# A change to a kernel

A Trainium2 kernel in raw Bass. Each change is traced through the code before it is run; then its result is given, and at the end why.

## The inputs

From the reference program:

~~~python
D_MODEL = 1024
BATCH = 1
SEQ = 1024
DEPTH = 2
DEC_BATCH = 8
DEC_SEQ = 4
PAST_LEN = 8192
PAGE_SIZE = 128
A_HEADS = 8
A_HEAD_DIM = 64
IDX_HEADS = 8
IDX_DIM = 64
TOPK_MAX = 256
IDX_Q_BLOCK = 64
ROPE_THETA = 10000.0
B_HEADS = 4
B_KEY_DIM = 128
B_VAL_DIM = 128
GLR_CHUNK = 16
POOL_WINDOWS = (2, 4, 8, 16)
POOL_GROUP = D_MODEL // len(POOL_WINDOWS)
POOL_BUF = max(POOL_WINDOWS) - 1
D_FF = -(-8 * D_MODEL // (3 * 256)) * 256
PLE_DIM = 256
RMS_EPS = 1e-6
N_AB_LAYERS = (DEPTH + 1) // 2
N_C_LAYERS = DEPTH // 2
A_Q = A_HEADS * A_HEAD_DIM
IDX_Q = IDX_HEADS * IDX_DIM
B_K = B_HEADS * B_KEY_DIM
B_V = B_HEADS * B_VAL_DIM
IN_SIZES = (A_Q, A_Q, A_Q, IDX_Q, IDX_DIM, IDX_HEADS, B_K, B_K, B_V, B_V)
IN_COLS = sum(IN_SIZES)
IN_OFFSETS = tuple(sum(IN_SIZES[:n]) for n in range(1, len(IN_SIZES)))
MIX_WIDTH = A_Q + B_V
kernel_name = 'hybrid_dsa_hgrn2_pool_decode_step'
~~~

The reference program's inputs, by name, type and shape:

~~~text
x_prompt: float32 [1, 1024, 1024]
x_sample: float32 [8, 4, 1024]
cache_k: float32 [1, 640, 128, 8, 64]
cache_v: float32 [1, 640, 128, 8, 64]
cache_kidx: float32 [1, 640, 128, 64]
state_glr: float32 [1, 8, 4, 128, 128]
state_pool: float32 [1, 8, 15, 1024]
page_table: int32 [8, 64]
p_prompt: float32 [2, 1, 1024, 256]
p_sample: float32 [2, 8, 4, 256]
mix_norm: float32 [2, 1024]
w_in: float32 [1, 1024, 4168]
w_out: float32 [1, 1024, 1024]
lb_logits: float32 [2, 512]
glr_norm: float32 [1, 128]
pool_w: float32 [1, 4, 256, 256]
pool_scale: float32 [1, 1024]
ffn_norm: float32 [2, 1024]
w_up: float32 [2, 1024, 5632]
w_down: float32 [2, 2816, 1024]
ple_norm: float32 [2, 1024]
w_ple_gate: float32 [2, 1024, 1024]
w_ple: float32 [2, 256, 1024]
final_norm: float32 [1024]
~~~

## The kernel

This version passes the check below. Parts that the changes do not touch are left out, as marked.

~~~python
from contextlib import ExitStack
import itertools
import math
import numpy as np
import concourse.bass as bass
from concourse import mybir
F32, F32R, I32, U32, U8 = mybir.dt.float32, mybir.dt.float32r, mybir.dt.int32, mybir.dt.uint32, mybir.dt.uint8
ALU, ACT, AX = mybir.AluOpType, mybir.ActivationFunctionType, mybir.AxisListType
P = 128
D = 1024
SEQ = 1024
BD, TD = 8, 4
NS = BD * TD
R = SEQ + NS
PAGE, NPAGES = 128, 64
PAST = PAGE * NPAGES
H, DH = 8, 64
# ... lines 18 to 21 left out
POOL_BUF = 15
WINDOWS = (2, 4, 8, 16)
EPS = 1e-6
KD = D // P
KF = FF // P
NT = SEQ // P
G, GC = 3, R // 3
COL = dict(aq=0, ak=512, av=1024, iq=1536, ik=2048, bq=2120, bf=2632, bi=3144, bg=3656)
IK_COLS = DH + H
QUARTER = PAST // 4
# ... lines 32 to 38 left out
def constants():
    half = DH // 2
    inv = (10000.0 ** (-np.arange(half) / half)).astype(np.float32)
# ... lines 42 to 70 left out
class Program:
# ... lines 72 to 79 left out
    def sb(self, ctx, name, shape, dt=F32):
        return ctx.enter_context(self.nc.sbuf_tensor(self.numbered(name), shape, dt))
    def sems(self, ctx, *names):
        sems = [self.nc.alloc_semaphore(self.numbered("s_" + n)) for n in names]
        self.in_use += sems
        ctx.callback(self.clear_sems)
        return sems
# ... lines 87 to 100 left out
def bank_cols(ps, b, n=G):
    return ps[:, b:b + n, 0:GC]
def grouped(ap):
    return ap.rearrange("p (g n) -> p g n", g=G)
def load_constants(k, ctx, block):
    io = k.io
    rows = k.sb(ctx, "vec_rows", [9 * KD, P])
    landed, turned = k.sems(ctx, "landed", "turned")
# ... lines 109 to 129 left out
    k.mix_w = [k.vec[:, i * KD:(i + 1) * KD] for i in range(2)]
    k.ffn_w = [k.vec[:, (2 + i) * KD:(3 + i) * KD] for i in range(2)]
    k.ple_w = [k.vec[:, (4 + i) * KD:(5 + i) * KD] for i in range(2)]
    k.pool_s = k.vec[:, 7 * KD:8 * KD]
    k.lb_logit = [k.vec[:, 8 * KD + i * BH:8 * KD + (i + 1) * BH] for i in range(2)]
class Norm:
    def __init__(self, k, ctx, hT, weight, square=None, total=None):
        self.k, self.hT, self.weight = k, hT, weight
        self.square = k.sb(ctx, "norm_square", [P, 2, R]) if square is None else square
        self.total = k.sb(ctx, "norm_total", [P, R])[:] if total is None else total
        self.squared, self.summed, self.ssq, self.rooted, self.normed = k.sems(
            ctx, "norm_squared", "norm_summed", "norm_ssq", "norm_rooted", "normed")
    def scalar(self, act):
        k = self.k
        for d in range(KD):
            if d >= 2:
                act.wait_ge(self.summed, max(1, d - 2))
            act.activation(self.square[:, d % 2, :], k.xT[:, d, :], ACT.Square).then_inc(self.squared, 1)
        for g in range(G):
            act.wait_ge(self.ssq, g + 1)
            act.activation(self.square[:, 0, g * GC:(g + 1) * GC], k.ps[:, g, 0:GC], ACT.Sqrt,
                           bias=k.eps[:, 0:1], scale=1.0 / D).then_inc(self.rooted, 1)
    def tensor(self, pe):
        k = self.k
        pe.wait_ge(self.summed, KD - 1)
        for g in range(G):
            pe.matmul(k.ps[:, g, 0:GC], k.ones[:], self.total[:, g * GC:(g + 1) * GC],
                      start=True, stop=True).then_inc(self.ssq, 1)
    def sum_up(self, dve):
        k, total = self.k, self.total
        for d in range(1, KD):
            dve.wait_ge(self.squared, d + 1)
            first = self.square[:, 0, :] if d == 1 else total
            dve.tensor_tensor(total, first, self.square[:, d % 2, :], ALU.add).then_inc(self.summed, 1)
            dve.drain()
        for g in range(G):
            dve.wait_ge(self.rooted, g + 1)
            dve.reciprocal(total[:, g * GC:(g + 1) * GC], self.square[:, 0, g * GC:(g + 1) * GC])
        dve.drain()
    def vector(self, dve):
        k, total = self.k, self.total
        self.sum_up(dve)
        for d in range(KD):
            dve.scalar_tensor_tensor(self.hT[:, d, :], k.xT[:, d, :], self.weight[:, d:d + 1], total,
                                     ALU.mult, ALU.mult).then_inc(self.normed, 1)
class SummedNorm(Norm):
    def scalar(self, act):
        k = self.k
        for g in range(G):
            act.wait_ge(self.ssq, g + 1)
            act.activation(self.square[:, 0, g * GC:(g + 1) * GC], k.ps[:, g, 0:GC], ACT.Sqrt,
                           bias=k.eps[:, 0:1], scale=1.0 / D).then_inc(self.rooted, 1)
    def tensor(self, pe):
        k = self.k
        for g in range(G):
            pe.matmul(k.ps[:, g, 0:GC], k.ones[:], self.total[:, g * GC:(g + 1) * GC],
                      start=True, stop=True).then_inc(self.ssq, 1)
    def sum_up(self, dve):
        for g in range(G):
            dve.wait_ge(self.rooted, g + 1)
            dve.reciprocal(self.total[:, g * GC:(g + 1) * GC], self.square[:, 0, g * GC:(g + 1) * GC])
        dve.drain()
def project_rows(k, ctx, block, chunks, scores=False, moves=None):
    io, ps, hT = k.io, k.ps, k.hT
# ... lines 194 to 199 left out
    RAW = 3
# ... lines 201 to 226 left out
    w_landed = k.sem_ring(ctx, "w_landed", 2)
    stored = k.sem_ring(ctx, "rows_stored", RAW)
    projected, taken, roped, turned, copied = k.sems(ctx, "projected", "taken", "roped", "turned", "copied")
# ... lines 230 to 298 left out
    def _(act):
        def take(j):
# ... lines 301 to 308 left out
            src, dst = ps[0:n, j % 4, 0:width[c]], raw[0:n, j % RAW, 0:width[c]]
# ... lines 310 to 312 left out
        def copy_turned(j):
# ... lines 314 to 316 left out
            src = ps[:, 4 + t % 4, :].rearrange("p (i n) -> p i n", n=P)
# ... lines 318 to 332 left out
    def _(pool):
        for j, (c, r) in enumerate(jobs):
# ... lines 335 to 343 left out
            if t >= RAW:
                pool.wait_ge(turned, t - RAW + 1)
# ... lines 346 to 358 left out
def lower_bound(k, ctx, block):
    t = k.sb(ctx, "lb_terms", [P, 5, BH])
    lb_ready, exped = k.sems(ctx, "lb_ready", "exped")
# ... lines 362 to 387 left out
class PromptScores:
    def __init__(self, k, ctx):
# ... lines 390 to 393 left out
        self.scored, self.rectified, self.weighted, self.summed, self.limited = k.sems(
            ctx, "scored", "rectified", "weighted", "summed", "limited")
    def tensor(self, pe, u):
        k, (i, h) = self.k, self.steps[u]
        w, row = (i + 1) * P, (h % 2) * DH
        if u >= 2:
            pe.wait_ge(self.rectified, u - 1)
        for a in range(0, w, 512):
            n = min(512, w - a)
            m = pe.matmul(k.ps[:, 4 + 2 * (u % 2) + a // 512, 0:n], k.iqT[row:row + DH, h // 2, i * P:(i + 1) * P],
                          k.ikT[row:row + DH, a:a + n], start=True, stop=True)
        m.then_inc(self.scored, 1)
    def scalar(self, act, u):
        k, (i, h) = self.k, self.steps[u]
        w, b = (i + 1) * P, 4 + 2 * (u % 2)
        relu = self.relu[:, u % 2, 0:w]
        act.wait_ge(self.scored, u + 1)
        if u >= 2:
            act.wait_ge(self.summed, u - 1)
        act.activation(relu, k.ps[:, b:b + 2, :].rearrange("p b n -> p (b n)")[:, 0:w], ACT.Relu).then_inc(self.rectified, 1)
        act.drain()
        act.activation(mask_of(k, i) if h == 0 else relu, relu, ACT.Copy, scale=k.iw[:, i, h:h + 1]).then_inc(self.weighted, 1)
# ... lines 416 to 485 left out
def mix_prompt(k, ctx, block):
    io, ps, mixT = k.io, k.ps, k.hT
# ... lines 488 to 490 left out
    SCORE, TURNED, WEIGHED, PROD, SIDE = 0, 4, 5, 6, 7
# ... lines 492 to 500 left out
    total = k.sb(ctx, "total", [P, 2, H])
    inv = k.sb(ctx, "inv", [P, H])
    invT = k.sb(ctx, "inv_turned", [H, P])
    heads = k.sb(ctx, "head_rows", [H, 4, P])
    v_landed, c_landed, h_landed, l_landed = k.sems(ctx, "v_landed", "c_landed", "h_landed", "l_landed")
    (scored, biased, exped, turned, copied, weighed, att_copied, inverted, inv_turned, inv_copied, spread, mixed) = k.sems(
# ... lines 507 to 529 left out
    const, s0_landed, state_stored = k.sems(ctx, "g_const", "g_s0_landed", "g_state_stored")
    (dif_made, dif_exped, scaled, multiplied, placed, edge_dif, edge_exp, qe_made, ke_turned, ke_copied, out_done,
     update_done, updated, squared, means, rstd_made, gated, out_turned, out_copied, s_update, snew_made,
     qm_made, vm_made, zeroed, out_kept) = k.sems(
# ... lines 534 to 557 left out
    def _(sp):
# ... lines 559 to 580 left out
        for c in range(2, tiles):
            sp.wait_ge(multiplied, nth_product[c - 1, 0])
# ... lines 583 to 585 left out
        sp.wait_ge(turned, turns)
# ... lines 587 to 594 left out
    def _(pe):
# ... lines 596 to 609 left out
        def turn(u, e, a):
# ... lines 611 to 613 left out
            if n:
                pe.wait_ge(copied, n)
            for j in range(4 * a, min(i + 1, 4 * a + 4)):
                m = pe.transpose(ps[:, TURNED, (j % 4) * P:(j % 4 + 1) * P], prob[:, u % 2, e, j * P:(j + 1) * P], k.ident[:])
            m.then_inc(turned, 1)
        def weigh(u):
            i, f = steps[u]
            pe.wait_ge(copied, nth_part(u, 2, 0))
# ... lines 622 to 631 left out
        def turn_inv(i):
            pe.wait_ge(inverted, i + 1)
            pe.wait_ge(updated, i + 1)
            pe.transpose(ps[0:H, SIDE, 0:P], inv[:], k.ident[:]).then_inc(inv_turned, 1)
# ... lines 636 to 641 left out
        def product(c, i):
# ... lines 643 to 655 left out
            m.then_inc(multiplied, 1)
        def turn_ke(c):
# ... lines 658 to 661 left out
            for h in range(BH):
                m = pe.transpose(ps[0:n, SIDE, h * P:(h + 1) * P], ke[:, h, 0:n], k.ident[:])
            m.then_inc(ke_turned, 1)
        def turn_out(c):
# ... lines 666 to 668 left out
            for h in range(BH):
                m = pe.transpose(ps[:, SIDE, h * P:h * P + n], on[0:n, h, :], k.ident[0:n, 0:n])
# ... lines 671 to 746 left out
    def _(dve):
        def bias(u, e):
# ... lines 749 to 752 left out
            if u >= 2:
                dve.wait_ge(turned, nth_part(u - 2, e, parts(u - 2)))
            dve.tensor_tensor_reduce(prob[:, u % 2, e, 0:w], scores(u, e), mask, -scale, -UNSEEN, ALU.add, ALU.min,
                                     top[:, u % 2, e:e + 1]).then_inc(biased, 1)
        def invert(i):
            dve.wait_ge(copied, nth_part((i + 1) * SLOTS - 1, 2, 0))
            if i:
                dve.wait_ge(inv_turned, i)
            dve.reciprocal(inv[:], total[:, i % 2, :]).then_inc(inverted, 1)
        def normalise_att(i):
            dve.wait_ge(spread, i + 1)
            dve.wait_ge(att_copied, i + 1)
            x = mixT[:, 0:4, i * P:(i + 1) * P]
            dve.tensor_tensor(x, x, ps[:, SIDE, :].rearrange("p (f n) -> p f n", f=4), ALU.mult).then_inc(mixed, 1)
        def scale_level(e):
# ... lines 768 to 770 left out
            if e >= 2:
                dve.wait_ge(multiplied, nth_product[levels[e - 2]] + 1)
# ... lines 773 to 786 left out
        def place(c, i):
            n, u = rows_of(c), nth_product[c, i]
            lvl = i if (c, i) in nth_level else LEVELS
            dve.wait_ge(multiplied, u + 1)
# ... lines 791 to 797 left out
            src = ps[0:n, PROD, :].rearrange("p (h t) -> p h t", h=BH)[:, :, 0:n]
            dve.copy_predicated(att[0:n, :, 0:n], level[0:n, lvl, 0:n][:, None, :].broadcast_to([n, BH, n]), src).then_inc(placed, 1)
# ... lines 800 to 806 left out
        def mean(c):
            n = rows_of(c)
            dve.wait_ge(squared, c + 1)
# ... lines 810 to 847 left out
            last = eb[:, h, TD - 1:NS:TD]
            dve.tensor_tensor(snew[:, h % 2], s0[:, :, h, :], last[:, :, None].broadcast_to([P, BD, P]), ALU.mult)
        def update_samples(h):
            dve.drain()
            dve.wait_ge(s_update, h + 1)
            dve.tensor_tensor(snew[:, h % 2], snew[:, h % 2],
                              ps[:, 2 * (h % 2):2 * (h % 2) + 2, :].rearrange("p a (b v) -> p (a b) v", v=P), ALU.add).then_inc(snew_made, 1)
        dve.memset(causal[:, 1, 0:P], 0.0)
        dve.memset(dif[:], 0.0).then_inc(zeroed, 1)
        dve.wait_ge(c_landed, 32)
        dve.drain()
        bias(0, 0)
        bias(0, 1)
        dve.memset(uq[:], 0.0)
        dve.memset(uk[:], 0.0)
        dve.memset(att[:], 0.0)
        dve.memset(state[:], 0.0)
        dve.drain()
        dve.wait_ge(g_landed[0], 48)
        scale_level(0)
        for c in range(tiles):
            for f in range(SLOTS):
# ... lines 870 to 875 stand in the diff
                    place(c, 2 * f)
                if u + 1 < len(steps):
# ... lines 878 to 885 stand in the diff
                        dve.wait_ge(g_landed[following[0] % 2], 48 * (following[0] // 2 + 1))
                    scale_level(nth_level[following])
                if f == 2:
                    edges(c)
                if (c, 2 * f + 1) in nth_product:
                    place(c, 2 * f + 1)
                if c and f == 1:
                    mean(c - 1)
                    invert(c - 1)
                if c and f == 2:
                    normalise(c - 1)
                if c == NT and f == 2:
                    split_queries()
                if c == NT and f == 3:
                    split_values(0)
                    split_values(1)
                    decay_samples(0)
                    decay_samples(1)
        for h in range(BH):
            update_samples(h)
            if h + 2 < BH:
# ... lines 907 to 912 left out
    def _(act):
        def exp(u, e):
# ... lines 915 to 919 left out
            act.activation(prob[:, u % 2, e, 0:w], prob[:, u % 2, e, 0:w], ACT.Exp, bias=top[:, u % 2, e:e + 1], scale=-1.0,
                           accum_out=total[:, i % 2, h:h + 1]).then_inc(exped, 1)
        def copy(u, e, a):
            act.wait_ge(turned, nth_part(u, e, a) + 1)
            if e == 0 and a == 0 and u >= 2:
                act.wait_ge(weighed, u - 1)
            cols = part_cols(u, a)
            act.copy(probT[:, u % 2, e].rearrange("p j n -> p (j n)")[:, cols], ps[:, TURNED, 0:cols.stop - cols.start]
                     ).then_inc(copied, 1)
        def copy_att(i):
            act.wait_ge(weighed, (i + 1) * SLOTS)
            act.copy(mixT[:, 0:4, i * P:(i + 1) * P], ps[:, WEIGHED, :].rearrange("p (f n) -> p f n", f=4)).then_inc(att_copied, 1)
        def copy_inv(i):
# ... lines 933 to 935 left out
            act.copy(invT[:], ps[0:H, SIDE, 0:P]).then_inc(inv_copied, 1)
# ... lines 937 to 948 left out
        def square(c):
# ... lines 950 to 953 left out
            act.activation(osq[0:n], ps[0:n, SIDE, :].rearrange("p (h v) -> p h v", h=BH), ACT.Square).then_inc(squared, 1)
            if c:
                act.wait_ge(out_turned, c)
            act.copy(on[0:n], ps[0:n, SIDE, :].rearrange("p (h v) -> p h v", h=BH)).then_inc(out_kept, 1)
        def copy_ke(c):
# ... lines 959 to 962 left out
            act.copy(ker[0:n], ps[0:n, SIDE, :].rearrange("p (h d) -> p h d", h=BH)).then_inc(ke_copied, 1)
        def copy_out(c):
            n = rows_of(c)
            act.wait_ge(out_turned, c + 1)
            src = ps[:, SIDE, :].rearrange("p (h t) -> p h t", h=BH)
            act.copy(mixT[:, BH:2 * BH, c * P:c * P + n], src[:, :, 0:n]).then_inc(out_copied, 1)
# ... lines 969 to 972 left out
        for c in range(tiles):
            for f in range(SLOTS):
# ... lines 975 to 978 left out
                if pair:
                    copy(u, 0, 0)
# ... lines 981 to 983 left out
                if pair and wide(u):
                    copy(u, 0, 1)
                if c and f == 0:
                    square(c - 1)
                if c and f == 2:
                    copy_inv(c - 1)
                if pair:
                    copy(u, 1, 0)
# ... lines 992 to 999 left out
                if pair and wide(u):
                    copy(u, 1, 1)
# ... lines 1002 to 1007 left out
        square(NT)
        copy_out(NT)
    @block.gpsimd
    def _(pool):
# ... lines 1012 to 1015 left out
        def edge(c):
# ... lines 1017 to 1021 left out
            pool.tensor_tensor(el[:, :, 0:n].rearrange("p h (m w) -> p h m w", w=span),
                               bs[:, :, :, span - 1:span].broadcast_to([P, BH, n // span, span]), bs, ALU.subtract
                               ).then_inc(edge_dif, 1)
        def make_dif(e):
# ... lines 1026 to 1032 left out
            pool.tensor_tensor(d4[:, :, :, 0, :], ref, b4[:, :, :, 0, :], ALU.subtract)
            pool.tensor_tensor(d4[:, :, :, 1, :], b4[:, :, :, 1, :], ref, ALU.subtract).then_inc(dif_made, 1)
# ... lines 1035 to 1040 left out
        for e, (c, i) in enumerate(levels):
# ... lines 1042 to 1053 left out
def score_sample(k, ctx, block):
    io, ps, hT = k.io, k.ps, k.hT
    N = BD * 4
    E16 = PAGE // 8
    order = [NT] + list(range(NT))
    LEAD = 3
    w_iq, w_ik = k.index_weights = index_weights(k)
    room = k.xT[:, 0:4, :].rearrange("p f n -> p (f n)")
    rows = room[:, 0:3 * D].rearrange("p (s n) -> p s n", s=3)
    square = room[:, 3 * D:4 * D]
# ... lines 1064 to 1082 left out
    w_landed = k.sem_ring(ctx, "w_landed", 2)
    sample_table, tables, rooted, x_scaled, x_turned, x_copied = k.sems(
        ctx, "sample_table", "tables", "rooted", "x_scaled", "x_turned", "x_copied")
    projected, taken, roped, iw_taken, iw_stored, index_stored, twice_made, ik_turned, ik_copied = k.sems(
        ctx, "projected", "taken", "roped", "iw_taken", "iw_stored", "index_stored", "twice_made", "ik_turned", "ik_copied")
    g_landed = k.sem_ring(ctx, "keys_landed", 4)
    pt_landed, pages_landed, weights_landed, bias_landed, placed = k.sems(
        ctx, "pt_landed", "pages_landed", "weights_landed", "bias_landed", "placed")
    (indexed, turned, copied, multiplied, weighted, iq_turned, blocks_made, new_scored, new_summed, new_turned,
     new_ready, sc_turned, sc_copied, zeroed, reduced) = k.sems(
        ctx, "indexed", "turned", "copied", "multiplied", "weighted", "iq_turned", "blocks_made", "new_scored",
# ... lines 1094 to 1096 left out
    def _(sp):
        def load_x(t):
            if t >= 3:
                sp.wait_ge(x_turned, t - 2)
            r = order[t]
            sp.dma_start(rows[:, t % 3, :], io["x_prompt"][0, r * P:(r + 1) * P, :]).then_inc(x_landed[t % 3], 16)
        src = io["page_table"].rearrange("b (k i) -> i b k", i=16)
        sp.dma_start(rows[0:NS, 0, :], io["x_sample"].rearrange("b t d -> (b t) d")).then_inc(x_landed[0], 16)
        sp.dma_start(w_iq, w_in[:, :, COL["iq"]:COL["iq"] + 512]).then_inc(w_landed[0], 16)
        sp.dma_start(k.part[:], io["c_part"]).then_inc(pt_landed, 16)
        for s in range(0, 8, 2):
            sp.dma_start(pages[s:P:8, :].rearrange("p (b k) -> p b k", b=BD), src,
                         allow_slow_non_contiguous=True).then_inc(pt_landed, 16)
        table = io["c_rope"].rearrange("t a d -> t (a d)")
        sp.dma_start(w_ik, w_in[:, :, COL["ik"]:COL["ik"] + IK_COLS]).then_inc(w_landed[1], 16)
        sp.dma_start(k.rope[0:NS, NT, :], table[SEQ:R]).then_inc(sample_table, 16)
# ... lines 1113 to 1115 left out
        sp.dma_start(k.rope[:, 0:NT, :], table[0:SEQ].rearrange("(r p) n -> p r n", p=P)).then_inc(tables, 16)
# ... lines 1117 to 1132 left out
    def _(pool):
        view = io["cache_kidx"][0].rearrange("g (s e) d -> (g s) (e d)", s=8)
        def gather(j):
            if j >= 4:
                pool.wait_ge(turned, 2 * (j - 3))
# ... lines 1138 to 1154 left out
        src = io["page_table"].rearrange("b (k i) -> i b k", i=16)
        for s in range(1, 8, 2):
            pool.dma_start(pages[s:P:8, :].rearrange("p (b k) -> p b k", b=BD), src,
# ... lines 1158 to 1167 left out
    def _(pe):
        def turn_x(t):
            r = order[t]
# ... lines 1171 to 1176 left out
            for d in range(KD):
                m = pe.transpose(ps[:, 6 + d // 4, (d % 4) * P:(d % 4) * P + n], rows[0:n, t % 3, d * P:(d + 1) * P], k.ident[0:n, 0:n])
            m.then_inc(x_turned, 1)
        def project(n, w, cols):
            pe.wait_ge(w_landed[n], 16)
# ... lines 1182 to 1184 left out
        def turn(j):
            pe.wait_ge(g_landed[j % 4], 16 * (j // 4 + 1))
            for a in range(2):
                if j >= 2:
                    pe.wait_ge(copied, 2 * j + a - 3)
# ... lines 1190 to 1192 left out
                m.then_inc(turned, 1)
        def multiply(j):
            if j >= 2:
                pe.wait_ge(weighted, j - 1)
            pe.wait_ge(copied, 2 * j + 2)
# ... lines 1198 to 1200 left out
            m.then_inc(multiplied, 1)
# ... lines 1202 to 1211 left out
        pe.transpose(ps[:, 6, 0:NS], rot[:, 512:512 + 2 * DH], k.ident[0:NS, 0:NS]).then_inc(ik_turned, 1)
# ... lines 1213 to 1231 left out
        pe.transpose(ps[0:NS, 7, 0:NS], news[:], k.ident[0:NS, 0:NS]).then_inc(new_turned, 1)
# ... lines 1233 to 1240 left out
    def _(act):
# ... lines 1242 to 1249 left out
        def copy_keys(j):
            for a in range(2):
                act.wait_ge(turned, 2 * j + a + 1)
                if j >= 2 and a == 0:
                    act.wait_ge(multiplied, j - 1)
                act.copy(keysT[:, j % 2, 4 * a:4 * a + 4, :], ps[:, 4 * (j % 2) + a, :].rearrange("p (e n) -> p e n", n=P)).then_inc(copied, 1)
# ... lines 1256 to 1258 left out
        act.copy(raw[:, 0:512], ps[0:NS, 2, :]).then_inc(taken, 1)
        act.wait_ge(projected, 2)
        act.activation(k.iw[0:NS, NT, :], ps[0:NS, 3, DH:IK_COLS], ACT.Copy, scale=float(np.float32(H ** -0.5) * DH ** -0.5)).then_inc(iw_taken, 1)
        act.copy(raw[:, 512:512 + DH], ps[0:NS, 3, 0:DH]).then_inc(taken, 1)
# ... lines 1263 to 1265 left out
        act.copy(k.ikT[:, SEQ:R], ps[:, 6, 0:NS]).then_inc(ik_copied, 1)
# ... lines 1267 to 1272 left out
    def _(dve):
# ... lines 1274 to 1279 left out
        def copy_x(t):
# ... lines 1281 to 1283 left out
            src = ps[:, 6:8, :].rearrange("p b (d n) -> p (b d) n", n=P)
# ... lines 1285 to 1304 left out
        for a in range(2):
            half = slice(a * DH, (a + 1) * DH)
            src = ps[half, 7, 0:H * NS].rearrange("p (h b t) -> p h b t", h=H, b=BD)
# ... lines 1308 to 1317 left out
        for j in range(N):
# ... lines 1319 to 1322 left out
            dve.wait_ge(multiplied, j + 1)
# ... lines 1324 to 1337 left out
        for g in range(4):
            dve.wait_ge(sc_turned, g + 1)
            dst = k.found[:, 0:QUARTER].rearrange("p (n e) -> p e n", e=E16)
            dve.tensor_copy(dst[:, 4 * g:4 * g + 4, :], ps[:, 4 + g % 2, :].rearrange("p (e n) -> p e n", n=P)).then_inc(sc_copied, 1)
def select_sample(k, ctx, block, chunks):
    io, ps = k.io, k.ps
# ... lines 1344 to 1371 left out
    landed, cand_landed, span_landed = k.sems(ctx, "landed", "cand_landed", "span_landed")
    found, counted, placed, folded, new_made, new_turned = k.sems(
# ... lines 1374 to 1391 left out
    project_rows(k, ctx, block, chunks, scores=True, moves={39: gather_candidates, 44: spread_spans})
# ... lines 1393 to 1507 left out
def attend_sample(k, ctx, block):
    io, ps, mixT, hT = k.io, k.ps, k.hT, k.hT
# ... lines 1510 to 1517 left out
    got = k.sb(ctx, "gathered", [P, RING, H * DH])
# ... lines 1519 to 1531 left out
    total = k.sb(ctx, "total", [P, 2, 2])
# ... lines 1533 to 1545 left out
    w_landed, stored_q, stored_k = (k.sem_ring(ctx, n, 2) for n in ("w_landed", "stored_q", "stored_k"))
    const_landed, stored_b = k.sems(ctx, "const_landed", "stored_b")
    multiplied, taken, key_made, log_taken, scanned = k.sems(
# ... lines 1549 to 1801 left out
class SplitWeights:
    def __init__(self, k, ctx, name, tiles):
# ... lines 1804 to 1806 left out
        self.high_made, self.ready = k.sems(ctx, f"{name}_high_made", f"{name}_split_ready")
    def load(self, sp, slot, at, src):
        sp.dma_start(self.raw[:, slot, at:at + src.shape[1], :], src).then_inc(self.landed[slot], 16)
    def high(self, act, slot, landed):
        act.wait_ge(self.landed[slot], landed)
        act.copy(self.ws[:, slot, 0], self.raw[:, slot]).then_inc(self.high_made, 1)
# ... lines 1813 to 1818 left out
def project_out(k, ctx, block):
    io, ps, mixT = k.io, k.ps, k.hT
    w_out = k.io["w_out"][0].rearrange("(k p) n -> p k n", p=P)
    mix = k.sb(ctx, "mix_split", [P, 2, KD, R], F32R)
    square = k.sb(ctx, "out_square", [P, R])
# ... lines 1824 to 1827 left out
    mix_high, mix_even, mix_odd, multiplied, added, squared, summed, prefetched, x_turned, x_copied = k.sems(
# ... lines 1829 to 1831 left out
    def _(sp):
        for s in range(2):
            weights.load(sp, s, 0, w_out[:, :, s * P:(s + 1) * P])
        def load_x(j):
            r, half = x_groups[j]
            n, cols = rows_of(r), slice(half * D // 2, (half + 1) * D // 2)
            src = io["x_prompt"][0, r * P:(r + 1) * P, cols] if r < NT else io["x_sample"].rearrange("b t d -> (b t) d")[:, cols]
            if j >= 4:
                sp.wait_ge(x_turned, j - 3)
            sp.dma_start(x_rows[0:n, j % 4, :], src).then_inc(x_landed[j % 4], 16)
# ... lines 1842 to 1854 left out
    def _(pe):
        def turn_x(j):
            r, half = x_groups[j]
# ... lines 1858 to 1866 left out
        for n in range(KD):
            s = n % 2
            pe.wait_ge(weights.ready, n + 1)
            if n >= 2:
                pe.wait_ge(added, n - 1)
            for d in range(KD):
# ... lines 1873 to 1877 left out
                if d == KD - 1:
                    m.then_inc(multiplied, 1)
# ... lines 1880 to 1882 left out
    def _(act):
        for d in range(KD):
            act.copy(mix[:, 0, d, :], mixT[:, d, :]).then_inc(mix_high, 1)
            if d < 2:
                weights.high(act, d, 16)
        for n in range(KD):
            if n + 2 < KD:
                act.wait_ge(multiplied, n + 1)
                weights.high(act, n % 2, 16 * ((n + 2) // 2 + 1))
            act.wait_ge(added, n + 1)
            if n >= 2:
                act.wait_ge(summed, n - 1)
            act.activation(square[:] if n else k.total[:], k.xT[:, n, :], ACT.Square).then_inc(squared, 1)
# ... lines 1896 to 1908 left out
    def _(dve):
        for d in range(0, KD, 2):
            mix_low(dve, d).then_inc(mix_even, 1)
        def copy_x(j):
            r, half = x_groups[j]
# ... lines 1914 to 1920 left out
        for n in range(KD):
# ... lines 1922 to 1925 left out
            dve.wait_ge(multiplied, n + 1)
            x = grouped(k.xT[:, n, :])
            dve.tensor_tensor(x, x, bank_cols(ps, 4 * (n % 2)), ALU.add).then_inc(added, 1)
            dve.wait_ge(squared, n + 1)
            if n:
                dve.tensor_tensor(k.total[:], k.total[:], square[:], ALU.add).then_inc(summed, 1)
# ... lines 1932 to 1942 left out
def ffn_embedding(k, ctx, block, layer):
    io, ps = k.io, k.ps
# ... lines 1945 to 1957 left out
    weight = (k.ffn_w[layer], k.ple_w[layer])
    landed = k.sem_ring(ctx, "w_landed", 2)
    p_landed = k.sem_ring(ctx, "p_landed", 3)
    (w_high, w_ready, h_high, h_ready, squared, summed, ssq, rooted) = k.sems(
        ctx, "w_high", "w_ready", "h_high", "h_ready", "squared", "summed", "ssq", "rooted")
    (gate_done, gate_taken, silu_done, up_done, hidden_high, hidden_ready, down_done, drained) = k.sems(
        ctx, "gate_done", "gate_taken", "silu_done", "up_done", "hidden_high", "hidden_ready", "down_done", "drained")
    (p_turned, p_high, p_split, ple_gate_done, ple_taken, gated, ple_done, termed, x_made) = k.sems(
# ... lines 1966 to 1975 left out
    def _(sp):
# ... lines 1977 to 1979 left out
        def p_load(r):
            n = rows_of(r)
            src = io["p_prompt"][layer, 0, r * P:(r + 1) * P, :] if r < NT else io["p_sample"][layer].rearrange("b t n -> (b t) n")
            sp.dma_start(rows[0:n, r % 3, :], src).then_inc(p_landed[r % 3], 16)
# ... lines 1984 to 2003 left out
    def _(pe):
# ... lines 2005 to 2019 left out
        def turn_p(r):
# ... lines 2021 to 2024 left out
            for i in range(KP):
                m = pe.transpose(ps[:, 6 + r % 2, i * P:i * P + n], rows[0:n, r % 3, i * P:(i + 1) * P], k.ident[0:n, 0:n])
# ... lines 2027 to 2104 left out
    def _(act):
        def high(slot, cols=W_COLS):
            act.copy(ws[:, slot, 0, 0:cols], raw_flat(k, slot, cols)).then_inc(w_high, 1)
# ... lines 2108 to 2116 left out
        def feed(s, d):
            act.activation(h[:, 0, d, :], k.xT[:, d, :], ACT.Copy, scale=weight[s][:, d:d + 1]).then_inc(h_high, 1)
# ... lines 2119 to 2122 left out
        def hidden_highs(before, parity):
            for i in range(2):
                act.wait_ge(drained, before + i)
                act.copy(hidden[:, parity, i, 0, :], exact).then_inc(hidden_high, 1)
# ... lines 2127 to 2163 left out
        for d in range(KD):
# ... lines 2165 to 2171 left out
            act.activation(exact if d else k.total[:], k.xT[:, d, :], ACT.Square).then_inc(squared, 1)
            act.wait_ge(p_turned, d + 1)
            act.copy(p_part(d, 0), p_bank(d)).then_inc(p_high, 1)
        act.wait_ge(p_turned, NT + 1)
        act.copy(p_part(NT, 0), p_bank(NT)).then_inc(p_high, 1)
# ... lines 2177 to 2181 left out
        def after(n):
# ... lines 2183 to 2185 left out
            if layer == 0:
# ... lines 2187 to 2189 left out
                act.activation(exact if n else k.total[:], k.xT[:, n, :], ACT.Square).then_inc(squared, 1)
# ... lines 2191 to 2198 left out
    def _(dve):
        def low(slot, j, cols=W_COLS):
            dve.wait_ge(w_high, j + 1)
            dve.tensor_tensor(ws[:, slot, 1, 0:cols], raw_flat(k, slot, cols), ws[:, slot, 0, 0:cols].bitcast(F32), ALU.subtract
                              ).then_inc(w_ready, 1)
        def feed(s, d):
            dve.wait_ge(h_high, s * KD + d + 1)
            dve.scalar_tensor_tensor(h[:, 1, d, :], k.xT[:, d, :], weight[s][:, d:d + 1], h[:, 0, d, :].bitcast(F32),
                                     ALU.mult, ALU.subtract).then_inc(h_ready, 1)
# ... lines 2208 to 2212 left out
        def take_gates(p):
            for i in range(2):
                dve.wait_ge(gate_done, 2 * p + 1 + i)
                dve.tensor_tensor(grouped(gate[:, i, :]), grouped(rstd), bank_cols(ps, 3 * i), ALU.mult).then_inc(gate_taken, 1)
# ... lines 2217 to 2221 left out
        def make(p, i):
            dve.wait_ge(up_done, 2 * p + 1 + i)
            dve.tensor_tensor(grouped(exact), grouped(gate[:, i, :]), bank_cols(ps, 3 * i), ALU.mult).then_inc(drained, 1)
        def hidden_low(p, i, parity):
            dve.wait_ge(hidden_high, 2 * p + 1 + i)
            dve.tensor_tensor(hidden[:, parity, i, 1, :], exact, hidden[:, parity, i, 0, :].bitcast(F32),
                              ALU.subtract).then_inc(hidden_ready, 1)
            dve.drain()
        def add(p, d):
            dve.wait_ge(down_done, KD * p + d + 1)
            x = grouped(k.xT[:, d, :])
            dve.tensor_tensor(x, x, bank_cols(ps, 3 * (d % 2)), ALU.add).then_inc(drained, 1)
        def stat(n):
            dve.wait_ge(squared, n + 1)
            if n % KD:
                dve.tensor_tensor(k.total[:], k.total[:], exact, ALU.add).then_inc(summed, 1)
# ... lines 2238 to 2268 left out
        def split_p(r):
            dve.wait_ge(p_high, r + 1)
            dve.tensor_tensor(p_part(r, 1), p_bank(r), p_part(r, 0).bitcast(F32), ALU.subtract).then_inc(p_split, 1)
# ... lines 2272 to 2284 left out
        def take_ple(n):
            dve.wait_ge(ple_gate_done, n + 1)
            dve.tensor_tensor(grouped(gate[:, n % 2, :]), grouped(rstd), bank_cols(ps, 3 * n if n < 2 else 0), ALU.mult
                              ).then_inc(ple_taken, 1)
        def update(n):
            dve.wait_ge(gated, n + 1)
            dve.wait_ge(ple_done, n + 1)
            dve.tensor_tensor(grouped(gate[:, n % 2, :]), grouped(gate[:, n % 2, :]), bank_cols(ps, 0 if n == 0 else 3), ALU.mult
                              ).then_inc(termed, 1)
            dve.drain()
            dve.tensor_tensor(k.xT[:, n, :], k.xT[:, n, :], gate[:, n % 2, :], ALU.add).then_inc(x_made, 1)
            dve.drain()
            if n + 2 < KD:
                low((BLOCKS + n) % 2, BLOCKS + n + 2, PLE_COLS)
            if layer == 0:
                stat(KD + n)
        take_ple(0)
        take_ple(1)
        update(0)
        update(1)
        for n in range(2, KD):
            take_ple(n)
# ... lines 2307 to 2332 stand in the diff
        sp.dma_start(w[:], io["pool_w"][0].rearrange("g (k p) n -> p g k n", p=P)).then_inc(w_landed, 16)
        sp.dma_start(inv[:].rearrange("p w n -> p (w n)"), io["c_invcnt"].broadcast_to([P, 16 * len(WINDOWS)])).then_inc(w_landed, 16)
        sp.dma_start(io["pool_sample"][0][:, 0:POOL_BUF - TD, :], io["state_pool"][0][:, TD:POOL_BUF, :]).then_inc(out_stored, 16)
        sp.wait_ge(last_copied, 1)
        sp.dma_start(io["pool_prompt"][0, 0], last[0:POOL_BUF, :]).then_inc(out_stored, 16)
        for b in range(BD):
            at = POOL_BUF + b * TD
            sp.dma_start(io["pool_sample"][0, b, POOL_BUF - TD:POOL_BUF, :], last[at:at + TD, :]).then_inc(out_stored, 16)
        prefetch(k, sp, 1, prefetched)
# ... lines 2342 to 2363 stand in the diff
                                  z[:, 2 * (d // 2) + i, g * GC:(g + 1) * GC], start=i == 0, stop=i == 1)
# ... lines 2365 to 2418 stand in the diff
    square = k.sb(ctx, "y_square", [P, D])
    weight = k.sb(ctx, "final_weight", [P, D])
    stat = k.sb(ctx, "y_stat", [P, 3, 3])
    stored = k.sem_ring(ctx, "y_stored", 3)
    w_landed, turned, rooted, copied = k.sems(ctx, "w_landed", "turned", "rooted", "copied")
    @block.tensor
    def _(pe):
        for r in range(NT + 1):
            n, b = rows_of(r), 2 * (r % 3)
            if r >= 3:
                pe.wait_ge(copied, r - 2)
            for d in range(KD):
                m = pe.transpose(ps[0:n, b + d // 4, (d % 4) * P:(d % 4 + 1) * P], k.xT[:, d, r * P:r * P + n], k.ident[:])
            m.then_inc(turned, 1)
    @block.scalar
    def _(act):
        for r in range(NT + 1):
            n, b, s = rows_of(r), 2 * (r % 3), r % 3
            act.wait_ge(turned, r + 1)
            if r >= 3:
                act.wait_ge(copied, r - 2)
            act.activation(square[0:n].rearrange("p (b n) -> p b n", b=2), ps[0:n, b:b + 2, :], ACT.Square,
# ... lines 2441 to 2444 left out
    def _(dve):
        dve.wait_ge(w_landed, 16)
        for r in range(NT + 1):
# ... lines 2448 to 2453 left out
            dve.scalar_tensor_tensor(rows[0:n, s, :].rearrange("p (b n) -> p b n", b=2), ps[0:n, b:b + 2, :], stat[0:n, s, 2:3],
                                     weight[0:n].rearrange("p (b n) -> p b n", b=2), ALU.mult, ALU.mult).then_inc(copied, 1)
    @block.sync
    def _(sp):
        sp.dma_start(weight[:], io["final_norm"].rearrange("(o n) -> o n", o=1).broadcast_to([P, D])).then_inc(w_landed, 16)
        for r in range(NT + 1):
            n = rows_of(r)
            sp.wait_ge(copied, r + 1)
            dst = io["y_prompt"][0, r * P:(r + 1) * P, :] if r < NT else io["y_sample"].rearrange("b t d -> (b t) d")
            sp.dma_start(dst, rows[0:n, r % 3, :]).then_inc(stored[r % 3], 16)
        for s in range(3):
            sp.wait_ge(stored[s], 16 * ((NT + 1 - s + 2) // 3))
def build(nc, io):
    scratch = {}
    for name, shape in dict(q_s=(NS, 512), iw_s=(NS, H), bi=(R, 512), bg=(R, 512),
                            gq=(BH, P, R), gk=(BH, P, R), gb=(BH, P, R)).items():
# ... lines 2470 to 2478 left out
    with k.keep:
        k.ps = k.keep.enter_context(nc.psum_tensor("ps", [P, 8, 512], F32))
        k.xT = k.sb(k.keep, "xT", [P, KD, R])
        k.ident = k.sb(k.keep, "ident", [P, P])
        k.ones = k.sb(k.keep, "ones", [P, P])
        k.eps = k.sb(k.keep, "eps", [P, 1])
        k.total = k.sb(k.keep, "square_total", [P, R])
        k.hT = k.sb(k.keep, "hT", [P, KD, R])
        k.vec = k.sb(k.keep, "vec", [P, 9 * KD])
        k.stage((load_constants,))
        with ExitStack() as mix:
            k.qT, k.kT = (k.sb(mix, n, [P, 4, R]) for n in ("qT", "kT"))
# ... lines 2491 to 2493 left out
            with ExitStack() as index:
                k.iqT = k.sb(index, "iqT", [P, 4, R])
                k.ikT = k.sb(index, "ikT", [P, R])
# ... lines 2497 to 2512 left out
_OUTS = dict(
    y_prompt=(1, SEQ, D), y_sample=(BD, TD, D),
    k_prompt=(1, 1, SEQ, H, DH), v_prompt=(1, 1, SEQ, H, DH), kidx_prompt=(1, 1, SEQ, DH),
    glr_prompt=(1, 1, BH, BK, BK), pool_prompt=(1, 1, POOL_BUF, D),
    k_sample=(1, BD, TD, H, DH), v_sample=(1, BD, TD, H, DH), kidx_sample=(1, BD, TD, DH),
    glr_sample=(1, BD, BH, BK, BK), pool_sample=(1, BD, POOL_BUF, D),
# ... lines 2519 to 2533 left out
~~~

## The check

Each version is built for the chip and then run in the instruction-level simulator with its race detector on. The run must end, and the outputs must be finite and agree with the reference within bounds. A version can fail by a data race, a semaphore race, a deadlock, NaN or inf, wrong values, a read of memory that it has not written, or a refusal by the build. The simulator fills memory that was never written with NaN and refuses most reads of bytes that still belong to an earlier tile.

## Change 1, to the kernel above

~~~diff
--- before.py
+++ after.py
@@ -870,6 +870,8 @@
                 u = SLOTS * c + f
                 if (c, 2 * f + 1) in nth_level:
                     scale_level(nth_level[c, 2 * f + 1])
+                if c and f == 3:
+                    normalise_att(c - 1)
                 if u + 1 < len(steps):
                     bias(u + 1, 0)
                 if (c, 2 * f) in nth_product:
@@ -878,8 +880,6 @@
                     bias(u + 1, 1)
                 if c and f == 1:
                     update_state(c - 1)
-                if c and f == 3:
-                    normalise_att(c - 1)
                 following = (c, 2 * f + 2) if f < 3 else (c + 1, 0)
                 if following in nth_level:
                     if f == 3:
@@ -2307,26 +2307,30 @@
             update(n)
 def pool_mix(k, ctx, block):
     io, ps = k.io, k.ps
-    hT = k.sb(ctx, "h_pool", [P, KD, R])
     SEG = POOL_BUF + TD
     HEAD = POOL_BUF + SEQ
     LEN = HEAD + BD * SEG
     BUF = BD * POOL_BUF
     OUT = POOL_BUF + NS
+    order = [d for g in range(len(WINDOWS) - 1, -1, -1) for d in (2 * g, 2 * g + 1)]
     z = k.sb(ctx, "z", [P, KD, R])
-    ext = k.sb(ctx, "ext", [P, 2, LEN])
+    ext = k.sb(ctx, "ext", [P, KD, LEN])
     sums = k.sb(ctx, "sums", [P, 2, LEN])
     inv = k.sb(ctx, "inv_count", [P, len(WINDOWS), 16])
     w = k.sb(ctx, "pool_w", [P, len(WINDOWS), 2, 2 * P])
     buf = k.sb(ctx, "buf_rows", [BUF, D])
-    bufT = k.sb(ctx, "bufT", [P, KD, BUF])
+    lastT = k.sb(ctx, "last_turned", [P, KD, OUT])
     last = k.sb(ctx, "last_rows", [OUT, D])
     fix = k.sb(ctx, "first_means", [P, 16])
-    w_landed, buf_landed, out_stored = k.sems(ctx, "w_landed", "buf_landed", "out_stored")
-    turned, copied, last_turned, last_copied, z_made, multiplied, added = k.sems(
-        ctx, "turned", "copied", "last_turned", "last_copied", "z_made", "multiplied", "added")
-    norm = SummedNorm(k, ctx, hT, k.mix_w[1], square=z[:, 0:2, :], total=k.total[:])
-    squared, prefetched = k.sems(ctx, "pool_squared", "prefetched")
+    buf_landed, w_landed, out_stored = k.sems(ctx, "buf_landed", "w_landed", "out_stored")
+    turned, copied, gathered, last_turned, last_copied, z_made, multiplied, added, x_squared = k.sems(
+        ctx, "turned", "copied", "gathered", "last_turned", "last_copied", "z_made", "multiplied", "added", "x_squared")
+    norm = SummedNorm(k, ctx, None, k.mix_w[1], square=z[:, 0:2, :], total=k.total[:])
+    (prefetched,) = k.sems(ctx, "prefetched")
+    def prompt(d):
+        return ext[:, d, POOL_BUF:HEAD]
+    def segments(d):
+        return ext[:, d, HEAD:LEN].rearrange("p (b r) -> p b r", r=SEG)
     @block.sync
     def _(sp):
         sp.dma_start(buf[:], io["state_pool"][0].rearrange("b r n -> (b r) n")).then_inc(buf_landed, 16)
@@ -2342,22 +2346,22 @@
         sp.wait_ge(out_stored, 16 * (BD + 2))
     @block.tensor
     def _(pe):
+        norm.tensor(pe)
         pe.wait_ge(buf_landed, 16)
         for d in range(KD):
             m = pe.transpose(ps[:, 4 + d // 4, (d % 4) * P:(d % 4) * P + BUF], buf[:, d * P:(d + 1) * P], k.ident[0:BUF, 0:BUF])
         m.then_inc(turned, 1)
-        norm.tensor(pe)
-        pe.wait_ge(norm.normed, KD)
+        pe.wait_ge(gathered, 1)
         for d in range(KD):
-            m = pe.transpose(ps[0:OUT, 6 + d // 4, (d % 4) * P:(d % 4 + 1) * P], hT[:, d, R - OUT:R], k.ident[:])
+            m = pe.transpose(ps[0:OUT, 6 + d // 4, (d % 4) * P:(d % 4 + 1) * P], lastT[:, d, :], k.ident[:])
         m.then_inc(last_turned, 1)
         pe.wait_ge(w_landed, 32)
         pe.wait_ge(copied, 1)
-        for d in range(KD):
-            b = 3 * (d % 2)
-            pe.wait_ge(z_made, 2 * (d // 2 + 1))
-            if d >= 2:
-                pe.wait_ge(added, d - 1)
+        for n, d in enumerate(order):
+            b = 3 * (n % 2)
+            pe.wait_ge(z_made, 2 * (n // 2 + 1))
+            if n >= 2:
+                pe.wait_ge(added, n - 1)
             for i in range(2):
                 for g in range(G):
                     m = pe.matmul(ps[:, b + g, 0:GC], w[:, d // 2, i, (d % 2) * P:(d % 2 + 1) * P],
@@ -2365,54 +2369,80 @@
             m.then_inc(multiplied, 1)
     @block.scalar
     def _(act):
+        norm.scalar(act)
         act.wait_ge(turned, 1)
-        act.copy(bufT[:], ps[:, 4:6, :].rearrange("p b (d n) -> p (b d) n", n=P)[:, :, 0:BUF]).then_inc(copied, 1)
-        norm.scalar(act)
+        seg = ext[:, :, HEAD:LEN].rearrange("p d (b r) -> p d b r", r=SEG)
+        for half in range(2):
+            src = ps[:, 4 + half, :].rearrange("p (d n) -> p d n", n=P)[:, :, 0:BUF].rearrange("p d (b r) -> p d b r", r=POOL_BUF)
+            for d in range(4):
+                x = act.copy(seg[:, 4 * half + d, :, 0:POOL_BUF], src[:, d])
+        x.then_inc(copied, 1)
+        act.wait_ge(norm.normed, 2 * KD)
+        act.copy(lastT[:, :, 0:POOL_BUF], ext[:, :, HEAD - POOL_BUF:HEAD])
+        for d in range(KD):
+            x = act.copy(lastT[:, d, POOL_BUF:OUT].rearrange("p (b t) -> p b t", t=TD), segments(d)[:, :, POOL_BUF:SEG])
+        x.then_inc(gathered, 1)
         act.wait_ge(last_turned, 1)
         act.copy(last[:].rearrange("p (b n) -> p b n", b=2), ps[0:OUT, 6:8, :]).then_inc(last_copied, 1)
-        act.wait_ge(multiplied, KD)
-        for d in range(KD):
-            act.wait_ge(added, d + 1)
-            act.activation(z[:, d, :] if d else k.total[:], k.xT[:, d, :], ACT.Square).then_inc(squared, 1)
+        for n, d in enumerate(order):
+            act.wait_ge(added, n + 1)
+            if n % 2 == 0:
+                act.wait_ge(multiplied, n + 2)
+            act.activation(z[:, d, :] if n else k.total[:], k.xT[:, d, :], ACT.Square).then_inc(x_squared, 1)
     @block.vector
     def _(dve):
-        norm.vector(dve)
-        dve.memset(ext[:, :, 0:POOL_BUF], 0.0)
-        dve.memset(sums[:], 0.0)
-        dve.wait_ge(copied, 1)
-        dve.wait_ge(w_landed, 32)
-        dve.drain()
-        for d in range(KD):
-            e = ext[:, d % 2, :]
-            wi = d // 2
-            seg = e[:, HEAD:LEN].rearrange("p (b r) -> p b r", r=SEG)
-            dve.tensor_copy(e[:, POOL_BUF:HEAD], hT[:, d, 0:SEQ])
-            dve.tensor_copy(seg[:, :, 0:POOL_BUF], bufT[:, d, :].rearrange("p (b r) -> p b r", r=POOL_BUF))
-            dve.tensor_copy(seg[:, :, POOL_BUF:SEG], hT[:, d, SEQ:R].rearrange("p (b t) -> p b t", t=TD))
-            dve.drain()
+        def window(n):
+            d = order[n]
+            wi, e, seg = d // 2, ext[:, d, :], segments(d)
             src, reach = e, 1
-            for n in range(wi + 1):
-                dst = sums[:, n % 2, :]
+            for i in range(wi + 1):
+                dst = sums[:, i % 2, :]
                 dve.tensor_tensor(dst[:, reach:LEN], src[:, reach:LEN], src[:, 0:LEN - reach], ALU.add)
                 dve.drain()
                 src, reach = dst, 2 * reach
             zp, zs = z[:, d, 0:SEQ], z[:, d, SEQ:R].rearrange("p (b t) -> p b t", t=TD)
-            dve.scalar_tensor_tensor(zp, src[:, POOL_BUF:HEAD], 1.0 / reach, e[:, POOL_BUF:HEAD], ALU.mult, ALU.subtract)
+            dve.tensor_tensor(fix[:], src[:, POOL_BUF:POOL_BUF + 16], inv[:, wi, :], ALU.mult)
             sseg = src[:, HEAD:LEN].rearrange("p (b r) -> p b r", r=SEG)
             dve.scalar_tensor_tensor(zs, sseg[:, :, POOL_BUF:SEG], 1.0 / reach, seg[:, :, POOL_BUF:SEG], ALU.mult, ALU.subtract)
-            dve.tensor_tensor(fix[:], src[:, POOL_BUF:POOL_BUF + 16], inv[:, wi, :], ALU.mult)
+            dve.scalar_tensor_tensor(zp[:, 16:SEQ], src[:, POOL_BUF + 16:HEAD], 1.0 / reach, e[:, POOL_BUF + 16:HEAD], ALU.mult, ALU.subtract)
             dve.drain()
             dve.tensor_tensor(zp[:, 0:16], fix[:], e[:, POOL_BUF:POOL_BUF + 16], ALU.subtract).then_inc(z_made, 1)
             dve.drain()
-        for d in range(KD):
-            dve.wait_ge(multiplied, d + 1)
+        def add(n):
+            d = order[n]
+            dve.wait_ge(multiplied, n + 1)
             x = grouped(k.xT[:, d, :])
-            dve.scalar_tensor_tensor(x, bank_cols(ps, 3 * (d % 2)), k.pool_s[:, d:d + 1], x, ALU.mult, ALU.add).then_inc(added, 1)
-        dve.wait_ge(squared, 1)
-        for d in range(1, KD):
-            dve.wait_ge(squared, d + 1)
-            dve.tensor_tensor(k.total[:], k.total[:], z[:, d, :], ALU.add)
-            dve.drain()
+            dve.scalar_tensor_tensor(x, bank_cols(ps, 3 * (n % 2)), k.pool_s[:, d:d + 1], x, ALU.mult, ALU.add).then_inc(added, 1)
+        def sum_square(n):
+            dve.wait_ge(x_squared, n + 1)
+            if n:
+                dve.tensor_tensor(k.total[:], k.total[:], z[:, order[n], :], ALU.add)
+                dve.drain()
+        dve.memset(ext[:, :, 0:POOL_BUF], 0.0)
+        dve.memset(sums[:, :, 0:POOL_BUF], 0.0)
+        norm.sum_up(dve)
+        for d in order:
+            dve.scalar_tensor_tensor(prompt(d), k.xT[:, d, 0:SEQ], norm.weight[:, d:d + 1], k.total[:, 0:SEQ],
+                                     ALU.mult, ALU.mult).then_inc(norm.normed, 1)
+            dve.scalar_tensor_tensor(segments(d)[:, :, POOL_BUF:SEG], k.xT[:, d, SEQ:R].rearrange("p (b t) -> p b t", t=TD),
+                                     norm.weight[:, d:d + 1], k.total[:, SEQ:R].rearrange("p (b t) -> p b t", t=TD),
+                                     ALU.mult, ALU.mult).then_inc(norm.normed, 1)
+        dve.wait_ge(copied, 1)
+        dve.wait_ge(w_landed, 32)
+        dve.drain()
+        window(0)
+        window(1)
+        for n in range(2, KD, 2):
+            window(n)
+            window(n + 1)
+            add(n - 2)
+            add(n - 1)
+            sum_square(n - 2)
+            sum_square(n - 1)
+        add(KD - 2)
+        add(KD - 1)
+        sum_square(KD - 2)
+        sum_square(KD - 1)
 def finish(k, ctx, block):
     io, ps = k.io, k.ps
     rows = k.sb(ctx, "y_rows", [P, 3, D])
~~~

### Trace

1. Hunks in order.
   - mix_prompt: DVE's `normalise_att(c - 1)` at f == 3 moves ahead of `bias(u + 1, 0)`, `place(c, 2 * f)` and `bias(u + 1, 1)`. It touches `spread`, `att_copied`, `mixed`, PSUM bank 7 and mixT.
   - pool_mix buffers: `h_pool` and `bufT` go, `ext` grows from 2 to KD slots, `lastT` appears. `order`, `gathered` and `x_squared` are new.
   - pool_mix tensor: the norm runs first, the history turns go to banks 4 and 5, the last rows to 6 and 7, and the matmuls follow `order`.
   - pool_mix scalar: history goes straight into ext, lastT is gathered, and squares follow `order`.
   - pool_mix vector: the normalised rows go into ext, and windows, adds and sums interleave.

2. Can the moved `normalise_att` deadlock? It waits `spread >= c` and `att_copied >= c`. The first trip is c = 1, f = 3. What now stands behind it is bias(u+1, 0), place(c, 6) and bias(u+1, 1). A cycle needs PE or ACT to require one of these before the spread or copy of c - 1.
   - The inverse chain is fed earlier: DVE's `invert(c - 1)` stands at f == 1, and ACT's `copy_inv(c - 1)` at f == 2, inside a slot whose copies concern the present u. Their probabilities rest on bias(u, e), issued in the previous slot.
   - `copy_att` waits `weighed >= 4 * c`, which concerns slots of tile c - 1.
   - product (c, 7) needs bank PROD emptied by place(c, 6). If PE issued that product before the spread, it would hang. PE's order (lines 671 to 746) is left out, as are ACT's lines 975 to 978 and 992 to 999. No printed line shows such a cycle.

3. Does the move create a data race? It reads bank SIDE after `spread` and writes mixT[:, 0:4] of tile c - 1 after `att_copied`. Both waits travel inside the function, and the `mixed` count per tile is unchanged. The instructions it passes touch prob, scores, att and PROD, not these bytes. No new conflict.

4. Space: LEN = 15 + 1024 + 8 * 19 = 1191. ext adds 6 * 1191 * 4 = 28,584 bytes and lastT 8 * 47 * 4 = 1,504. h_pool frees 33,792 and bufT 3,840. The total shrinks.

5. `SummedNorm(k, ctx, None, ...)`: is hT used? Only `Norm.vector` reads it, and that is no longer called; `sum_up`, `scalar` and `tensor` do not. `norm.weight` and `norm.normed` exist. Fine.

6. PE and ACT at the start. `norm.tensor` writes banks 0 to 2, and ACT's square roots read each after `ssq`. PE goes on to transposes into banks 4 and 5 after `buf_landed`; input 120 rows, output [128, 120] at column steps of 128. ACT waits `turned`, then makes eight copies [P, 8, 15] from PSUM into `seg[:, 4 * half + d, :, 0:POOL_BUF]`. The increment sits on the eighth. The Trainium skill states ScalarE's queue is strict FIFO and that an engine-attached increment fires on completion, so the eighth's completion covers the earlier ones.

7. Who writes each byte of ext? DVE memsets columns 0 to 14 of every slot; the first scale writes 15 to 1038; the second writes segment columns 15 to 18; ACT writes segment columns 0 to 14. The sets are disjoint and full. DVE then waits `copied` and drains before `window(0)`, which orders all four for its reads.

8. Scaling reads k.total after `sum_up`, which ends in a drain. Operands for the sample are [P, 8, 4] on out, in0 and in1, with a [P, 1] scalar; all are SBUF from partition 0. `normed` reaches 16, and ACT waits `2 * KD` = 16, so lastT reads only finished columns: HEAD - 15 to HEAD, and segment columns 15 to 18. This reproduces the old hT columns 1009 to 1055. PE waits `gathered`, then turns [128, 47] into ps[0:47] of banks 6 and 7, one column block per d. SP's stores still wait `last_copied`.

9. `sums` is now cleared only in columns 0 to 14. Are unwritten columns read? order = [6, 7, 4, 5, 2, 3, 0, 1], so window(0) has wi = 3.
   - i = 0 writes sums0[1:1191] from ext.
   - i = 1 writes sums1[2:] and reads sums0[0], which is cleared.
   - i = 2 writes sums0[4:] and reads sums1[0:2], cleared.
   - i = 3 writes sums1[8:] and reads sums0[0:], written or cleared.
   
   Columns below 15 stay zero because ext is zero there. Later windows find the same. The first clear is drained by `sum_up` before use. No NaN arises.

10. Window outputs: `fix` is 16 wide, zs covers the sample, `zp[:, 16:SEQ]` takes offset POOL_BUF + 16 to HEAD, 1008 columns each, and after a drain `zp[:, 0:16]` comes from fix. Every column of z[:, d] is written once and `z_made` rises once. reach is 16, 8, 4, 2 by group, matching WINDOWS and `inv[:, wi, :]`.

11. Matmul loop. n = 0: d = 6, banks 0 to 2, z_made >= 2, reads z 6 and 7. n = 1: banks 3 to 5; `copied >= 1` protects 4 and 5. n = 2 waits z_made 4 and added 1, so bank set 0 is empty. n = 7 waits z_made 8 and added 6. The norm's reads of banks 0 to 2 precede z_made through `rooted`. DVE's `add(n)` reads banks 3 * (n % 2) after multiplied n + 1, while PE may fill only the other set. No collision.

12. Cycle test: DVE does window 0, 1, 2, 3, then add 0 and 1 (multiplied 1 and 2, which need z_made 2), then sum_square(0), which needs ACT's n = 0: added 1 and multiplied 2. Both are available. At the middle, n = 4: windows 4 and 5, add 2 and 3 need z_made 4 and added 1, 2. At the end ACT n = 6 waits multiplied 8, which needs z_made 8 and added 6; all were issued before sum_square(6). ACT reaches this loop after `last_turned`, which PE issues before its matmuls and which needs only `gathered`. No cycle.

13. ACT's square writes z[:, d]: does PE still read it? Both products of a pair read z 2g and 2g + 1. At even n ACT waits multiplied n + 2, covering both; odd n inherits it. For n = 0 it writes k.total, last read by the scaling, which `added` 1 follows on DVE. sum_square(0) only waits, and sum_square(1) adds z[7] after x_squared 2; later adds have drains between. xT is squared after its own add. z 0 and 1, the norm's square buffer, are read by the reciprocals before window(6) and window(7) on the same queue, with drains. Closed.

14. Weighing: the pool rewrite balances in counts, coverage and banks. The riskiest new access there is the window's read of `sums` with the smaller clear, closed by `dve.memset(sums[:, :, 0:POOL_BUF], 0.0)` and the reach pattern. The remaining doubt is a deadlock from the moved `normalise_att` against left-out PE lines; nothing printed shows it. The forecast is a pass.

Verdict before the run: it passes the check (chance of passing: 84 in 100).

### Result

The version passed the check. It also gave the right result on a Trainium2 chip.

## Why change 1 passed

A near version failed with a data race:

~~~text
RaceCondition: Single-core race (core 0)
READ(first_means) without proper synchronization with prior op WRITE(first_means) which is DVE instruction #1470, but this READ is only synchronized with DVE instructions through #1469.
Prior Instruction I-14206 : DVE TensorTensor out=[dt.float32@first_means_set:[[16, 128], [1, 16]]] in=[dt.float32@sums_set+1206:[[2382, 128], [1, 16]], dt.float32@inv_count_set+48:[[64, 128], [1, 16]]] op=AluOpType.mult 
Current Instruction I-14209 : DVE TensorTensor out=[dt.float32@z_set+6336:[[8448, 128], [1, 16]]] in=[dt.float32@first_means_set:[[16, 128], [1, 16]], dt.float32@ext_set+7161:[[9528, 128], [1, 16]]] op=AluOpType.subtract  update:S[s_z_made]++1
~~~

From that version to this one:

~~~diff
--- before.py
+++ after.py
@@ -2406,4 +2406,5 @@
             dve.scalar_tensor_tensor(zs, sseg[:, :, POOL_BUF:SEG], 1.0 / reach, seg[:, :, POOL_BUF:SEG], ALU.mult, ALU.subtract)
             dve.scalar_tensor_tensor(zp[:, 16:SEQ], src[:, POOL_BUF + 16:HEAD], 1.0 / reach, e[:, POOL_BUF + 16:HEAD], ALU.mult, ALU.subtract)
+            dve.drain()
             dve.tensor_tensor(zp[:, 0:16], fix[:], e[:, POOL_BUF:POOL_BUF + 16], ALU.subtract).then_inc(z_made, 1)
             dve.drain()
~~~

The place most easily broken is `window`. `fix` is now written first, two `scalar_tensor_tensor` instructions follow, and then `zp[:, 0:16]` reads `fix[:]`. All of these are on DVE. The `dve.drain()` printed before the last subtraction keeps it right.

The near version lacks only that drain. The message names the pair exactly: instruction #1470 writes `first_means`, and I-14209 reads it while synchronized only through #1469. Its offsets are those of `window(0)`: z at 6336 = 6 * 1056, and ext at 7161 = 6 * 1191 + 15. Two DVE instructions between the write and the read did not count as an order for the detector.

The rule comes from the message: queue order alone does not order a read after a write on one engine. The Trainium skill's VectorE page also says that a read-after-write on one engine is not made safe by the pipeline flush. It adds that one intervening DVE op removed the staleness in its measured cases. So whether the near version would go wrong on a chip is not run. The skill's PSUM page says an explicit drain waits for the engine to go fully idle.

The kernel before the change had the same `fix` subtraction, also behind a `dve.drain()`. The rest of the rewrite rests on the semaphore waits and drains that steps 6 to 13 trace.

The trace in hindsight. The forecast was right. Step 10 decided it, since it places the subtraction from `fix` "after a drain"; it did not dwell on why that line matters, and step 14 named the cleared part of `sums` as the riskiest access instead. Step 13 has one harmless slip: it says the reciprocals read z 0 and 1, but `SummedNorm.sum_up` reads only `self.square[:, 0, ...]`, which is z 0. No step's conclusion is found false: the sizes in step 4, the window reaches in step 9 and the counts in steps 11 to 13 recompute. Step 2 rested on left-out PE and ACT lines; the run settles that the moved `normalise_att` does not deadlock in the simulator or on the chip.

To carry over. When a rewrite reorders DVE instructions around a small scratch such as `fix`, check that an explicit drain or semaphore wait still stands between its write and its read; instructions in between do not satisfy the race detector.
